# A change to a kernel

A Trainium2 kernel in raw Bass. Each change is traced through the code before it is run; then its result is given, and at the end why.

## The inputs

From the reference program:

~~~python
D_MODEL = 1024
BATCH = 1
SEQ = 512
DEPTH = 1
CTX_LEN = 256
GRID_W = 64
ATTN_HEADS = 8
ATTN_KV_HEADS = 2
ATTN_GROUP = ATTN_HEADS // ATTN_KV_HEADS
HEAD_DIM = 128
ROPE_AXIS_DIM = HEAD_DIM // 2
ROPE_THETA = 10000.0
Q_BLOCK = 128
GDN_HEADS = 8
GDN_DK = 128
GDN_DV = 128
GDN_CHUNK = 64
SHORT_CONV = 3
D_FF = 2816
FFN_CONV = 3
NORM_EPS = 1e-6
ATTN_Q_W = ATTN_HEADS * HEAD_DIM
ATTN_KV_W = ATTN_KV_HEADS * HEAD_DIM
GDN_QK_W = GDN_HEADS * GDN_DK
GDN_V_W = GDN_HEADS * GDN_DV
GDN_CONV_W = 2 * GDN_QK_W + GDN_V_W
IN_SPLITS = (ATTN_KV_W, ATTN_KV_W, GDN_CONV_W, 2 * GDN_HEADS, 2 * GDN_HEADS, ATTN_Q_W, GDN_V_W, 2 * D_MODEL)
CTX_COLS = 2 * ATTN_KV_W + GDN_CONV_W + 4 * GDN_HEADS
IN_COLS = CTX_COLS + ATTN_Q_W + GDN_V_W + 2 * D_MODEL
DEPTH_2 = 2
CHUNK = 64
D_MIX = D_MODEL
POOL_WIDTH = D_MIX // 4
DIFF_WIDTH = D_MIX // 2
GLA_WIDTH = D_MIX // 4
POOL_WINDOWS = (2, 4, 8, 16)
POOL_GROUPS = len(POOL_WINDOWS)
POOL_GDIM = POOL_WIDTH // POOL_GROUPS
EPS = 1e-6
def setup_inputs(seed=0):
    out = dict(first_inputs(seed))
    for name, value in second_inputs(seed + 1).items():
        if name != "x":
            out[name + "_2"] = value
    return out
def setup_inputs(seed=0):
    import zlib
    import numpy as np
    out = dict(_drawn_inputs(seed))
    spreads = {}
    factors = {'q_norm_w': 8.0,
     'k_norm_w': 8.0,
     'gdn_norm_w': 5.855,
     'ffn_conv_b': 4.752,
     'diff_lq2_2': 5.708,
     'gla_b_gate_2': 3.51,
     'gla_norm_g_2': 3.23}
    for name, (base, spread) in spreads.items():
        noise = np.random.default_rng([zlib.crc32(name.encode()), seed]).standard_normal(out[name].shape)
        drawn = base * np.exp(spread * noise) if base else spread * noise
        out[name] = jnp.asarray(drawn.astype(out[name].dtype))
    for name, factor in factors.items():
        out[name] = (out[name] * factor).astype(out[name].dtype)
    return out
~~~

## The kernel

This version passes the check below. Parts that the changes do not touch are left out, as marked.

~~~python
from contextlib import ExitStack, nullcontext
import concourse.bass as bass
import numpy as np
from concourse import mybir
F32 = mybir.dt.float32
F32R = mybir.dt.float32r
ALU = mybir.AluOpType
ACT = mybir.ActivationFunctionType
AX_X = mybir.AxisListType.X
P = 128
D = 1024
KD = D // P
LAT, CTX = 512, 256
TOK = LAT + CTX
TT, TL = TOK // P, LAT // P
EPS = 1e-6
HD = 128
HEADS, KV_HEADS = 8, 2
GROUP = HEADS // KV_HEADS
GH = 8
FF = 2816
KF = FF // P
GRID_W = 64
# ... lines 24 to 26 left out
DEPTH2 = 2
FF2 = 4096
KF2 = FF2 // P
DH2 = 4
GLA_C = 64
NCH = LAT // GLA_C
RING = 4
# ... lines 34 to 39 left out
    at = 0
# ... lines 41 to 50 left out
    at = 0
# ... lines 52 to 99 left out
    row, col = np.floor(tok / GRID_W), tok % GRID_W
# ... lines 101 to 106 left out
        self.sem, self.base, self.total = sem, 0, 0
    def one(self):
        self.total += 1
        return self.sem, 1
    def dma(self):
        self.total += 16
        return self.sem, 16
    def at(self, n):
        return self.sem, self.base + n
def build(nc, t_vecs, t_mats, t_tabs, t_rope, t_x, t_w, out):
    with ExitStack() as top:
        signals = {}
        def sig(name):
            if name not in signals:
                signals[name] = Signal(top.enter_context(nc.semaphore(name)))
            return signals[name]
        joint = []
        def stage_block():
            return nullcontext(joint[-1]) if joint else nc.Block()
        def stage_end():
            for s in signals.values():
                s.base = s.total
        taken = {}
        def sb(ctx, name, *shape):
            taken[name] = taken.get(name, 0) + 1
            name = name if taken[name] == 1 else f"{name}_{taken[name]}"
            return ctx.enter_context(nc.sbuf_tensor(name, [P, *shape], F32))
        def sbr(ctx, name, *shape):
            taken[name] = taken.get(name, 0) + 1
            name = name if taken[name] == 1 else f"{name}_{taken[name]}"
            return ctx.enter_context(nc.sbuf_tensor(name, [P, *shape], F32R))
# ... lines 138 to 147 left out
        mod = sb(top, "mod", 48, 2)
        ps = top.enter_context(nc.psum_tensor("ps", [P, 8, 512], F32))
        def vec(name, i=0, n=1):
            return vecs[:, VEC[name] + i:VEC[name] + i + n]
        def tab(name, i=0, n=P):
            return tabs[:, TAB[name] + i:TAB[name] + i + n]
        ident, ones = tab("ident"), tab("ones")
        units, whole = [], []
        def add(name, split=True):
# ... lines 157 to 165 left out
        for layer in range(DEPTH2):
# ... lines 167 to 174 left out
            for name in ("in2", "out2", "mlp1a", "mlp2a", "mlp1b", "mlp2b"):
                add(f"{name}_{layer}")
        n_split = [n - sum(whole[:n]) for n in range(len(units))]
# ... lines 178 to 185 stand in the diff
                if m >= 0 and whole[m]:
# ... lines 187 to 198 left out
        def split_hi(act, j):
            for n, slot, width in ready_to_split("hi", j):
                act.wait_ge(loaded[n % RING], 16 * (n // RING + 1))
                if n >= 2:
                    act.wait_ge(unit_used.sem, n - 1)
                nc.scalar.copy(w_hi[:, slot, 0:width], ring[:, n % RING, 0:width]).then_inc(*hi_ok.one())
        def split_lo(dve, j):
            for n, slot, width in ready_to_split("lo", j):
                dve.wait_ge(hi_ok.sem, n_split[n] + 1)
                if n >= 2:
                    dve.wait_ge(unit_used.sem, n - 1)
                nc.vector.tensor_tensor(w_lo[:, slot, 0:width], ring[:, n % RING, 0:width],
                                        as_f32(w_hi[:, slot, 0:width]), ALU.subtract).then_inc(*lo_ok.one())
        def unit(pe):
            n = at["used"]
            at["used"] += 1
            if whole[n]:
                pe.wait_ge(loaded[n % RING], 16 * (n // RING + 1))
                return ring[:, n % RING, :]
            pe.wait_ge(lo_ok.sem, n_split[n] + 1)
            return w_hi[:, n_split[n] % 2, :], w_lo[:, n_split[n] % 2, :]
        def pair(n):
            return ps[:, 2 * (n % 4):2 * (n % 4) + 2, :].rearrange("p b n -> p (b n)")
        def product(pe, w, src, dst, n_tok, k0=0, nk=KD, start=True, stop=True):
# ... lines 223 to 230 left out
        def product_tok(pe, w, src, dst_of, n_tiles, cols, k0=0, nk=KD, start=True, stop=True):
# ... lines 232 to 287 left out
                def _(pool):
                    nc.gpsimd.memset(cs[:], 0.0).then_inc(*cleared.one())
# ... lines 290 to 345 left out
        def norm_steps(ctx, src, dst, n_tok, scale_of, shift_of=None, summed=False):
# ... lines 347 to 355 left out
            def norm_act(act):
                if not summed:
                    for k in range(KD):
# ... lines 359 to 365 stand in the diff
                if split:
# ... lines 367 to 383 left out
            def norm_dve(dve):
# ... lines 385 to 398 left out
                for k in range(KD):
                    if split and k > 1:
                        dve.wait_ge(*low.at(np_ * (k - 1)))
                    for p, (a, b) in enumerate(parts):
                        y = sq[:, k % 2, a:b] if split else dst[:, k, a:b]
                        nc.vector.scalar_tensor_tensor(
                            out=y, in0=src[:, k, a:b], scalar=scale_of(k, p),
                            in1=root[:, a:b], op0=ALU.mult, op1=ALU.mult).then_inc(*scaled.one())
                    if split and k >= 1:
                        low_parts(k - 1)
# ... lines 409 to 418 stand in the diff
        def stage_norm(src, dst, n_tok, *args, store=None, **kwargs):
            scaled, stored = sig("norm_scaled"), sig("norm_stored")
# ... lines 421 to 424 left out
                    def _(sp):
                        stream_weights(sp, 0)
                        if store is not None:
                            for k in range(KD):
                                sp.wait_ge(*scaled.at(k + 1))
                                sp.dma_start(store[k], dst[:, k, :]).then_inc(*stored.dma())
                            sp.wait_ge(*stored.at(16 * KD))
                    @block.scalar
                    def _(act):
                        norm_act(act)
                    @block.tensor
                    def _(pe):
                        norm_pe(pe)
                    @block.vector
                    def _(dve):
                        norm_dve(dve)
# ... lines 441 to 459 left out
                    def _(sp):
                        sp.dma_start(rope[:], t_rope).then_inc(*rope_in.dma())
                        stream_weights(sp, 2 + n_items)
# ... lines 463 to 600 left out
                    def _(sp):
                        per = n_rest // HEADS
                        for h in range(HEADS):
                            stream_weights(sp, per * (h + 1))
                            sp.wait_ge(*o_ok.at(h + 1))
                            sp.dma_start(spill[h], o[:, h % 2, :]).then_inc(*spilled[h % 2].dma())
                        for c in range(2):
                            sp.wait_ge(*spilled[c].at(8 * HEADS))
# ... lines 609 to 720 left out
                    def _(sp):
                        stream_weights(sp, n_items + 1, ahead=0)
                        for k in range(KD):
                            sp.wait_ge(*whole_ok.at(k + 1))
                            sp.dma_start(spill[k], hw[:, k % 2, :]).then_inc(*spilled[k % 2].dma())
                        for c in range(2):
                            sp.wait_ge(*spilled[c].at(8 * KD))
                    @block.gpsimd
                    def _(pool):
                        nc.gpsimd.memset(cb[:], 0.0).then_inc(*pad_ok.one())
                        for k in range(KD):
                            if k >= 2:
                                pool.wait_ge(*spilled[k % 2].at(16 * (k // 2)))
                            nc.gpsimd.tensor_tensor(hw[:, k % 2, :], as_f32(h[0][:, k, 0:LAT]),
                                                    as_f32(h[1][:, k, 0:LAT]), ALU.add).then_inc(*whole_ok.one())
# ... lines 736 to 864 left out
        def stage_gdn(q, kk, v, beta, log_a, o_tok):
# ... lines 866 to 882 left out
            G, STEPS, CS = 4, TT, CTX // P
# ... lines 884 to 955 left out
                    def _(sp):
                        sp.wait_ge(*pD.at(n_of(STEPS - 1, G - 1)))
                        sp.wait_ge(*pY5.at(d_of(STEPS - 1, 1)))
                        stream_weights(sp, 0)
# ... lines 960 to 1252 left out
                        def part(name, g):
                            return lambda h: buf[name][:, g, h * P:(h + 1) * P]
# ... lines 1255 to 1439 left out
        def stage_gdn_out(h, o_tok, gdn, attn, y, mats, spill_h, spill_attn):
# ... lines 1441 to 1445 left out
            with ExitStack() as s:
# ... lines 1447 to 1450 left out
                with stage_block() as block:
# ... lines 1452 to 1505 left out
                    def _(dve):
# ... lines 1507 to 1523 left out
                        for n in range(GH):
# ... lines 1525 to 1533 left out
                            nc.vector.tensor_tensor(gdn[1][:, n, :], go[:, n % 2, :], as_f32(gdn[0][:, n, :]),
                                                    ALU.subtract).then_inc(*low.one())
                            dve.wait_ge(*a_hi.at(n + 1))
# ... lines 1537 to 1546 stand in the diff
                        stream_weights(sp, 4 * KD)
# ... lines 1548 to 1574 left out
                    def _(dve):
                        split_lo(dve, 1)
                        for n in range(2 * KD):
# ... lines 1578 to 1583 stand in the diff
                                                    ALU.mult).then_inc(*prod_ok.one())
                            if n % 2:
                                dve.wait_ge(*prod_ok.at(n + 1))
# ... lines 1587 to 1631 stand in the diff
                    @block.gpsimd
                    def _(pool):
                        for n in range(1, KD - 1):
                            for i in range(n_sums):
                                pool.wait_ge(*sq_ok.at(n * n_sums + i + 1))
                                if n > 1:
                                    pool.wait_ge(*add_ok.at((n - 2) * n_sums + i + 1))
                                nc.gpsimd.tensor_tensor(acc[:, i, :], acc[:, i, :], sq[:, i, n % 2, :],
# ... lines 1640 to 1649 stand in the diff
                                if n > 2:
# ... lines 1651 to 1656 stand in the diff
                                                 scale=split[1](n)).then_inc(*x_hi.one())
                        for n in range(KD):
                            if n > 0:
# ... lines 1660 to 1671 stand in the diff
                            dve.wait_ge(*x_hi.at(n + 1))
# ... lines 1673 to 1689 stand in the diff
                            if gain_of is None:
                                nc.vector.tensor_tensor(x[:, n, :], x[:, n, :], ps[:, n % 4, :],
                                                        ALU.add).then_inc(*done.one())
                            else:
                                nc.vector.scalar_tensor_tensor(out=x[:, n, :], in0=ps[:, n % 4, :],
                                                               scalar=gain_of(n), in1=x[:, n, :], op0=ALU.mult,
# ... lines 1696 to 1701 stand in the diff
                                                  sig("silu_done"), sig("up_done"))
            pad_ok, gain_ok = sig("pad_zero"), sig("merge_prod")
            n_items = 2 * KF
            with ExitStack() as s:
# ... lines 1706 to 1708 left out
                hi_done, lo_done = sig("mid_hi"), sig("mid_lo")
# ... lines 1710 to 1718 stand in the diff
                            pool.wait_ge(*conv_ok.at(2 * j + 2))
                            val = cv[:, (2 * j + 1) % 4, :]
                            nc.gpsimd.tensor_tensor(val, cv[:, (2 * j) % 4, :], val, ALU.mult).then_inc(*done.one())
                    @block.tensor
                    def _(pe):
# ... lines 1724 to 1738 stand in the diff
                            nc.scalar.copy(mid[0][:, j, :], cv[:, (2 * j + 1) % 4, :]).then_inc(*hi_done.one())
# ... lines 1740 to 1754 left out
                    def _(dve):
                        norm_dve(dve)
                        split_lo(dve, 1)
                        nc.vector.tensor_tensor(gain2[:], vec("final", 0, KD), vec("norm1", 0, KD),
                                                ALU.mult).then_inc(*gain_ok.one())
# ... lines 1760 to 1763 left out
                        for n in range(n_items):
# ... lines 1765 to 1780 left out
                            nc.vector.scalar_tensor_tensor(out=y, in0=x[:, 2:2 + LAT], scalar=vecs[:, c + 2:c + 3],
                                                           in1=y, op0=ALU.mult,
                                                           op1=ALU.add).then_inc(*conv_ok.one())
                            if n % 2 == 0 and n >= 4:
                                low(n // 2 - 2)
# ... lines 1786 to 1793 stand in the diff
                    [(kind, h) for h in range(DH2) for kind in ("dk", "dq")] + [("pin", i) for i in range(2)] + \
# ... lines 1795 to 1810 left out
            pv_ok, o_ok, sq_ok = sig("pv_done"), sig("pv_evac"), sig("qk_sq")
            lam_ok, lame_ok, lams_ok = sig("lam_dve"), sig("lam_exp"), sig("lam_sum")
# ... lines 1813 to 1818 stand in the diff
                return n if n < 3 else (n - HEAD) % 2
# ... lines 1820 to 1827 left out
# ... lines 1828 to 1844 stand in the diff
# ... lines 1845 to 1862 left out
                with stage_block() as block:
                    @block.sync
                    def _(sp):
# ... lines 1866 to 1871 stand in the diff
# ... lines 1872 to 1886 left out
# ... lines 1887 to 1892 stand in the diff
                            if k1 == KD:
                                mm.then_inc(*unit_used.one())
# ... lines 1895 to 1976 left out
                        def pool_mix(tile):
                            c = (2 + 2 * layer + tile) * P
                            pe.wait_ge(*l_ok.at(6 + 4 * tile))
# ... lines 1980 to 1986 stand in the diff
                                                 stop=True).then_inc(*lams_ok.one())
                        pe.wait_ge(*rs_ok.at(1))
# ... lines 1989 to 2058 left out
                                head_back((s - 3) // 2)
# ... lines 2060 to 2067 stand in the diff
                                                 bias=tab("eps", 0, 1)).then_inc(*root_ok.one())
# ... lines 2069 to 2145 left out
                        for s in range(SLOTS):
# ... lines 2147 to 2182 left out
                            if s % 2 == 0 and s > 0:
                                h = (s - 2) // 2
# ... lines 2185 to 2192 stand in the diff
                        lv = vec("lam", 4 * layer, 4).rearrange("p (m w) -> p w m", w=2)
# ... lines 2194 to 2320 left out
                        for s in range(SLOTS):
# ... lines 2322 to 2343 left out
                            if s == 0:
                                dve.wait_ge(*d_ok.at(23))
# ... lines 2346 to 2358 stand in the diff
            with ExitStack() as s:
                r = sb(s, "relu", 2, LAT)
                r2 = sb(s, "relu_sq", 2, LAT)
# ... lines 2362 to 2380 stand in the diff
                            act.wait_ge(*evac.at(n + 1))
# ... lines 2382 to 2384 left out
                    def _(dve):
# ... lines 2386 to 2390 left out
                        for n in range(n_tiles):
# ... lines 2392 to 2399 left out
                            dve.wait_ge(*squared.at(n + 1))
# ... lines 2401 to 2406 stand in the diff
        def spill(name):
            return nc.dram_tensor(name, (KD, P, LAT), F32, kind="Internal").ap()
        def split_pair(ctx, name, *shape):
            return sbr(ctx, name + "_hi", *shape), sbr(ctx, name + "_lo", *shape)
        spill_h, spill_attn = spill("spill_h"), spill("spill_attn")
        with ExitStack() as s:
# ... lines 2413 to 2428 left out
                stage_gdn(gq_, gk_, gv_, beta, log_a, o_tok)
# ... lines 2430 to 2471 stand in the diff
    out = []
# ... lines 2473 to 2487 left out
    def put(name, a, at=0):
# ... lines 2489 to 2502 left out
    mats = np.zeros((P, 6 * P), f32)
# ... lines 2504 to 2522 left out
    mod = _units(i["w_mod"][0], 2 * P, 4)
# ... lines 2524 to 2538 left out
        p_in, dq, dk, dv, gq, gk, gv, gr, gg = [w[:, o[n]:o[n + 1]] for n in range(9)]
# ... lines 2540 to 2544 left out
        for s, half in enumerate("ab"):
# ... lines 2546 to 2572 left out
~~~

## The check

Each version is built for the chip and then run in the instruction-level simulator with its race detector on. The run must end, and the outputs must be finite and agree with the reference within bounds. A version can fail by a data race, a semaphore race, a deadlock, NaN or inf, wrong values, a read of memory that it has not written, or a refusal by the build. The simulator fills memory that was never written with NaN and refuses most reads of bytes that still belong to an earlier tile.

## Change 1, to the kernel above

~~~diff
--- before.py
+++ after.py
@@ -178,8 +178,8 @@
         loaded = [top.enter_context(nc.semaphore(f"unit_loaded{s}")) for s in range(RING)]
         unit_used, hi_ok, lo_ok = sig("unit_used"), sig("w_hi_made"), sig("w_lo_made")
         at = {"issued": 0, "used": 0, "hi": 0, "lo": 0}
-        def stream_weights(sp, n_stage, ahead=RING):
-            at["stage_end"] = unit_used.base + max(n_stage, 1) - (0 if ahead else 1)
+        def stream_weights(sp, n_stage, ahead=RING, beyond=0):
+            at["stage_end"] = unit_used.base + max(n_stage, 1) - (0 if ahead else 1) + beyond
             last = min(at["used"] + n_stage + ahead, len(units))
             for n in range(at["issued"], last):
                 m = n - RING
@@ -359,7 +359,7 @@
                         if k > 1:
                             act.wait_ge(*sum_ok.at(k - 1))
                         nc.scalar.activation(sq[:, k % 2, :], src[:, k, 0:n_tok], ACT.Square).then_inc(*sq_ok.one())
-                    act.wait_ge(*sum_ok.at(KD))
+                act.wait_ge(*sum_ok.at(0 if summed else KD))
                 nc.scalar.activation(root[:], acc[:, 0:n_tok], ACT.Sqrt, scale=1.0 / D,
                                      bias=tab("eps", 0, 1)).then_inc(*root_ok.one())
                 split_hi(act, 1)
@@ -409,10 +409,10 @@
                 if split:
                     low_parts(KD - 1)
             return norm_act, norm_pe, norm_dve
-        def product_of_norm(pe, w, src, dst):
+        def product_of_norm(pe, w, src, dst, first=1):
             low = sig("norm_low")
             for k in range(KD):
-                pe.wait_ge(*low.at(k + 1))
+                pe.wait_ge(*low.at(k + first))
                 mm = product(pe, tuple(p[:, k * P:(k + 1) * P] for p in w), src, dst, LAT, k0=k, nk=1,
                              start=k == 0, stop=k == KD - 1)
             return mm
@@ -1537,10 +1537,9 @@
                             nc.vector.tensor_tensor(attn[1][:, n, :], y[:, n, :], as_f32(attn[0][:, n, :]),
                                                     ALU.subtract).then_inc(*a_lo.one())
             stage_end()
-        def stage_merge(h, attn, gdn, y):
+        def stage_merge(h, attn, gdn, y, gate):
             gate_ok, prod_ok, done = sig("merge_gate"), sig("merge_prod"), sig("merged")
             with ExitStack() as s:
-                gate = sb(s, "merge_gates", 2, LAT)
                 with stage_block() as block:
                     @block.sync
                     def _(sp):
@@ -1578,6 +1577,8 @@
                             split_lo(dve, 2 * n + 2)
                             dve.wait_ge(*gate_ok.at(n + 1))
                             split_lo(dve, 2 * n + 3)
+                            if n == 2 * KD - 1:
+                                continue
                             dve.wait_ge(*unit_used.at(2 * n + 2))
                             dst = y[:, n // 2, :] if n % 2 == 0 else gate[:, 1, :]
                             nc.vector.tensor_tensor(dst, gate[:, n % 2, :], ps[:, 2 + n % 2, :],
@@ -1587,45 +1588,68 @@
                                 nc.vector.tensor_tensor(y[:, n // 2, :], y[:, n // 2, :], gate[:, 1, :],
                                                         ALU.add).then_inc(*done.one())
             stage_end()
-        def stage_project(src, x, nk, gain_of=None, load=None, sums=True, split=None, first_gain=None):
+        def last_merge(y, gate):
+            prod_ok, done = sig("merge_prod"), sig("merged")
+            def on_vector(dve):
+                dve.wait_ge(*unit_used.at(0))
+                nc.vector.tensor_tensor(gate[:, 1, :], gate[:, 1, :], ps[:, 3, :], ALU.mult).then_inc(*prod_ok.one())
+                dve.wait_ge(*prod_ok.at(1))
+                nc.vector.tensor_tensor(y[:, KD - 1, :], y[:, KD - 1, :], gate[:, 1, :], ALU.add).then_inc(*done.one())
+            def ready(k):
+                return done.at(1) if k == KD - 1 else done.at(k + 2 - KD)
+            return list(range(KD)), ready, lambda: unit_used.at(-2), None, on_vector
+        def stage_project(src, x, nk, gain_of=None, load=None, sums=True, split=None, first_gain=None, arrival=None,
+                          scaled_to=None):
             sq_ok, sum_ok, add_ok = sig("norm_sq"), sig("norm_sum"), sig("o_ss")
             done, high, low = sig("gemm_evac"), sig("src_hi"), sig("src_lo")
             x_hi, x_lo = sig("norm_hi"), sig("norm_low")
             per = -(-nk // 8)
-            given = isinstance(src, tuple)
+            given = arrival is None
+            if not given:
+                order, ready, src_free, late_act, late_dve = arrival
             n_sums = 0 if not sums else 1 if first_gain is None else 2
             with ExitStack() as s:
+                xs = src if given else (sbr(s, "src_hi_buf", nk, LAT), sbr(s, "src_lo_buf", nk, LAT))
                 sq = sb(s, "project_sq", 2, 2, LAT)
                 acc = sb(s, "project_acc", 2, LAT)
-                xs = src if given else (sbr(s, "src_hi_buf", nk, LAT), sbr(s, "src_lo_buf", nk, LAT))
                 with stage_block() as block:
                     @block.sync
                     def _(sp):
                         if load is not None:
                             for k in range(KD):
                                 sp.dma_start(x[:, k, :], load[k][:, 0:LAT]).then_inc(*norm_in[k].dma())
-                        stream_weights(sp, KD * per)
+                        stream_weights(sp, KD * per, beyond=1)
                     @block.tensor
                     def _(pe):
                         for n in range(KD):
-                            if n > 3:
-                                pe.wait_ge(*done.at(n - 3))
+                            pe.wait_ge(*done.at(n - 3 if given else max(n - 3, 0)))
                             for u in range(per):
                                 w = unit(pe)
+                                if given and n == 0:
+                                    pe.wait_ge(*sig("mid_lo").at(min(8 * u + 8, nk) - nk))
                                 if given or n:
                                     mm = product(pe, w, xs, ps[:, n % 4, :], LAT, k0=8 * u,
                                                  nk=min(8, nk - 8 * u), start=u == 0, stop=u == per - 1)
                                 else:
-                                    for k in range(nk):
-                                        pe.wait_ge(*low.at(k + 1))
+                                    for i, k in enumerate(order):
+                                        pe.wait_ge(*low.at(i + 1))
                                         mm = product(pe, tuple(p[:, k * P:(k + 1) * P] for p in w), xs,
-                                                     ps[:, 0, :], LAT, k0=k, nk=1, start=k == 0,
-                                                     stop=k == nk - 1)
+                                                     ps[:, 0, :], LAT, k0=k, nk=1, start=i == 0,
+                                                     stop=i == nk - 1)
                                 mm.then_inc(*unit_used.one())
-                        for i in range(n_sums):
+                        if scaled_to is not None:
+                            pe.wait_ge(*add_ok.at(KD - 2))
+                            pe.wait_ge(*sq_ok.at(KD))
+                            for t in range(TL):
+                                c = slice(t * P, (t + 1) * P)
+                                nc.tensor.matmul(ps[:, 4, t:t + 1], acc[:, 0, c], ones[:, 0:1], start=True, stop=False)
+                                mm = nc.tensor.matmul(ps[:, 4, t:t + 1], sq[:, 0, (KD - 1) % 2, c], ones[:, 0:1],
+                                                      start=False, stop=True)
+                            mm.then_inc(*sum_ok.one())
+                        for i in range(n_sums if scaled_to is None else 0):
                             pe.wait_ge(*add_ok.at((KD - 2) * n_sums))
                             nc.tensor.matmul(ps[:, 4 + i, :], ones, acc[:, i, :], start=True, stop=False)
-                        for i in range(n_sums):
+                        for i in range(n_sums if scaled_to is None else 0):
                             pe.wait_ge(*sq_ok.at((KD - 1) * n_sums + i + 1))
                             nc.tensor.matmul(ps[:, 4 + i, :], ones, sq[:, i, (KD - 1) % 2, :], start=False,
                                              stop=True).then_inc(*sum_ok.one())
@@ -1640,10 +1664,16 @@
                                                         ALU.add).then_inc(*add_ok.one())
                     @block.scalar
                     def _(act):
+                        if not given:
+                            act.wait_ge(*src_free())
+                            for i, k in enumerate(order):
+                                if i == nk - 1:
+                                    if late_act is not None:
+                                        late_act(act)
+                                    split_hi(act, 1)
+                                act.wait_ge(*ready(k))
+                                nc.scalar.copy(xs[0][:, k, :], src[:, k, :]).then_inc(*high.one())
                         split_hi(act, 1)
-                        if not given:
-                            for k in range(nk):
-                                nc.scalar.copy(xs[0][:, k, :], src[:, k, :]).then_inc(*high.one())
                         def squares(n):
                             act.wait_ge(*done.at(n + 1))
                             for i in range(n_sums):
@@ -1651,6 +1681,10 @@
                                     act.wait_ge(*add_ok.at((n - 3) * n_sums + i + 1))
                                 nc.scalar.activation(sq[:, i, n % 2, :] if n else acc[:, i, :], x[:, n, :], ACT.Square,
                                                      scale=first_gain(n) if i else 1.0).then_inc(*sq_ok.one())
+                        def scaled_part(n):
+                            act.wait_ge(*done.at(n + 1))
+                            nc.scalar.activation(scaled_to[:, n, :], x[:, n, :], ACT.Copy,
+                                                 scale=vec("final2", n)).then_inc(*x_hi.one())
                         def high_part(n):
                             act.wait_ge(*done.at(n + 1))
                             nc.scalar.activation(split[0][0][:, n, :], x[:, n, :], ACT.Copy,
@@ -1660,12 +1694,18 @@
                                 if split is not None:
                                     high_part(n - 1)
                                 squares(n - 1)
+                                if scaled_to is not None:
+                                    scaled_part(n - 1)
                             for u in range(per):
                                 act.wait_ge(*unit_used.at(per * n + u + 1))
-                                split_hi(act, per * n + u + 2)
+                                if per * n + u + 1 < KD * per:
+                                    split_hi(act, per * n + u + 2)
                         if split is not None:
                             high_part(KD - 1)
                         squares(KD - 1)
+                        if scaled_to is not None:
+                            scaled_part(KD - 1)
+                        split_hi(act, KD * per + 1)
                     @block.vector
                     def _(dve):
                         def low_part(n):
@@ -1673,17 +1713,21 @@
                             nc.vector.scalar_tensor_tensor(out=split[0][1][:, n, :], in0=x[:, n, :], scalar=split[1](n),
                                                            in1=as_f32(split[0][0][:, n, :]), op0=ALU.mult,
                                                            op1=ALU.subtract).then_inc(*x_lo.one())
-                        split_lo(dve, 1)
                         if not given:
-                            for k in range(nk):
-                                dve.wait_ge(*high.at(k + 1))
+                            for i, k in enumerate(order):
+                                if i == nk - 1:
+                                    late_dve(dve)
+                                    split_lo(dve, 1)
+                                dve.wait_ge(*high.at(i + 1))
                                 nc.vector.tensor_tensor(xs[1][:, k, :], src[:, k, :], as_f32(xs[0][:, k, :]),
                                                         ALU.subtract).then_inc(*low.one())
+                        split_lo(dve, 1)
                         for n in range(KD):
                             if load is not None:
                                 dve.wait_ge(*norm_in[n].at(16))
                             for u in range(per):
-                                split_lo(dve, per * n + u + 2)
+                                if per * n + u + 1 < KD * per:
+                                    split_lo(dve, per * n + u + 2)
                                 if u == 0 and n > 0 and split is not None:
                                     low_part(n - 1)
                             dve.wait_ge(*unit_used.at(per * (n + 1)))
@@ -1696,6 +1740,7 @@
                                                                op1=ALU.add).then_inc(*done.one())
                         if split is not None:
                             low_part(KD - 1)
+                        split_lo(dve, KD * per + 1)
             stage_end()
         def stage_up(h, mid, norm, gain2):
             evac, taps, conv_ok, silu_ok, done = (sig("gemm_evac"), sig("conv_tap"), sig("conv_done"),
@@ -1710,9 +1755,10 @@
                 with stage_block() as block:
                     @block.sync
                     def _(sp):
-                        stream_weights(sp, n_items)
+                        stream_weights(sp, n_items, beyond=1)
                     @block.gpsimd
                     def _(pool):
+                        pool.wait_ge(*unit_used.at(0))
                         nc.gpsimd.memset(cb[:], 0.0).then_inc(*pad_ok.one())
                         for j in range(KF):
                             pool.wait_ge(*silu_ok.at(j + 1))
@@ -1724,15 +1770,14 @@
                         norm_pe(pe)
                         for n in range(n_items):
                             w = unit(pe)
-                            if n > 3:
-                                pe.wait_ge(*evac.at(n - 3))
+                            pe.wait_ge(*evac.at(n - 3))
                             mm = product(pe, w, h, ps[:, n % 4, :], LAT) if n else \
                                 product_of_norm(pe, w, h, ps[:, 0, :])
                             mm.then_inc(*unit_used.one())
                     @block.scalar
                     def _(act):
+                        norm_act(act)
                         act.wait_ge(*pad_ok.at(1))
-                        norm_act(act)
                         split_hi(act, 1)
                         def high(j):
                             act.wait_ge(*done.at(j + 1))
@@ -1786,8 +1831,9 @@
                         low(KF - 2)
                         low(KF - 1)
             stage_end()
-        def root_of_sum(bank, dst, root_ok):
-            nc.scalar.activation(dst[:], ps[:, bank, :], ACT.Sqrt, scale=1.0 / D,
+        def root_of_sum(act, bank, dst, root_ok):
+            act.wait_ge(*sig("norm_sum").at(0))
+            nc.scalar.activation(dst, ps[:, bank, :], ACT.Sqrt, scale=1.0 / D,
                                  bias=tab("eps", 0, 1)).then_inc(*root_ok.one())
         def stage_mixer(layer, u, x, first_gain, rstd, mats, mix):
             kinds = [("gg", 0), ("gk", 0), ("gq", 0)] + [("gv", i) for i in range(2)] + [("dv", i) for i in range(4)] + \
@@ -1813,6 +1859,11 @@
             hroot_ok, hrs_ok, hn_ok = sig("qk_root"), sig("qk_rstd"), sig("qk_normed")
             back_ok, back_evac = sig("o_tr"), sig("back_evac")
             scan_ok, silu_ok, done = sig("conv_done"), sig("silu_done"), sig("merged")
+            def gated(p, silu_done, back_done, done):
+                nc.vector.wait_ge(*silu_done)
+                nc.vector.wait_ge(*back_done)
+                nc.vector.tensor_tensor(mix[:, 6 + p, :], mix[:, 6 + p, :], gr[:, p, :],
+                                        ALU.mult).then_inc(*done.one())
             def feature(n):
                 return n if n < 3 else n - 6
             def bank(n):
@@ -1828,17 +1879,18 @@
             def both_scores(i):
                 return ps[:, 4 + 2 * (i % 2):6 + 2 * (i % 2), 0:(i % TL + 1) * P]
             with ExitStack() as s:
+                dq, dk, dv = sb(s, "diff_q", DH2, LAT), sb(s, "diff_k", DH2, LAT), sb(s, "diff_v", TL, DH2 * P)
                 gq, gk, gg = sb(s, "gla_q", LAT), sb(s, "gla_k", LAT), sb(s, "gla_g", LAT)
-                gv, gr = sb(s, "gla_v", TL, 256), sb(s, "gla_r", 2, LAT)
-                dq, dk, dv = sb(s, "diff_q", DH2, LAT), sb(s, "diff_k", DH2, LAT), sb(s, "diff_v", TL, DH2 * P)
-                cs_ = sb(s, "pool_csum", 2, 16 + LAT)
-                pw = sb(s, "pool_mean", 2, LAT)
+                gv = sb(s, "gla_v", TL, 256)
                 xg = sb(s, "gla_x", 3, LAT)
                 bc, ex = sb(s, "gla_cum", LAT), sb(s, "gla_exp", LAT)
                 kt = sb(s, "gla_kend_tok", TL, P)
                 at_ = sb(s, "gla_att", TL, 4, P)
                 st = sb(s, "gla_state", NCH, 64)
                 gss = sb(s, "gla_sums", 16)
+                cs_ = sb(s, "pool_csum", 2, 16 + LAT)
+                pw = sb(s, "pool_mean", 2, LAT)
+                gr = sb(s, "gla_r", 2, LAT)
                 pr = sb(s, "diff_probs", 2, 2, LAT)
                 pt = sb(s, "diff_probsT", 2, LAT)
                 o = sb(s, "diff_o", 2, TL, P)
@@ -1866,6 +1918,7 @@
                         stream_weights(sp, n_units)
                     @block.gpsimd
                     def _(pool):
+                        pool.wait_ge(*unit_used.at(0))
                         nc.gpsimd.memset(cs_[:, :, 0:16], 0.0).then_inc(*l_ok.one())
                         nc.gpsimd.memset(st[:, 0, :], 0.0).then_inc(*l_ok.one())
                         for tile in range(2):
@@ -1887,6 +1940,8 @@
                     def _(pe):
                         def part(w, n, k0, k1):
                             for k in range(k0, k1):
+                                if n == 0:
+                                    pe.wait_ge(*sig("norm_low").at(k + 1 - KD))
                                 for wi, xi in ((0, 0), (0, 1), (1, 0)):
                                     mm = nc.tensor.matmul(ps[:, bank(n), :], w[wi][:, k * P:(k + 1) * P], u[xi][:, k, :],
                                                           start=k == wi == xi == 0, stop=k == KD - 1 and wi == 1)
@@ -1980,7 +2035,9 @@
                             pe.wait_ge(*backs["turn"])
                             back(nc.tensor.matmul(ps[:, 2, :], mats[:, c:c + P], pw[:, tile, :], start=True, stop=True))
                         for n in range(3):
-                            part(unit(pe), n, 0, KD)
+                            w = unit(pe)
+                            pe.wait_ge(*evac.at(n - 3))
+                            part(w, n, 0, KD)
                             if n == 0:
                                 pe.wait_ge(*lam_ok.at(1))
                                 nc.tensor.matmul(ps[:, 7, 0:2], ones, lam[:, 0:2], start=True,
@@ -2060,8 +2117,7 @@
                     @block.scalar
                     def _(act):
                         split_hi(act, 1)
-                        nc.scalar.activation(rstd[:] if first_gain is None else first, ps[:, 4, :], ACT.Sqrt,
-                                             scale=1.0 / D, bias=tab("eps", 0, 1)).then_inc(*root_ok.one())
+                        root_of_sum(act, 4, rstd[:] if first_gain is None else first, root_ok)
                         if first_gain is not None:
                             act.wait_ge(*mid_ok.at(2))
                             nc.scalar.activation(rstd[:], second, ACT.Sqrt, scale=1.0 / D,
@@ -2185,8 +2241,6 @@
                                 act.wait_ge(*sq_ok.at(TL * (h + 1)))
                                 nc.scalar.activation(oss[:, TL * h:TL * h + TL], oss[:, TL * h:TL * h + TL], ACT.Sqrt,
                                                      bias=tab("eps", 0, 1)).then_inc(*hroot_ok.one())
-                        act.wait_ge(*evac.at(feature(n_units - 1) + 1))
-                        nc.scalar.activation(gr[:, 1, :], gr[:, 1, :], ACT.Silu).then_inc(*silu_ok.one())
                     @block.vector
                     def _(dve):
                         split_lo(dve, 1)
@@ -2346,13 +2400,23 @@
                                 nc.vector.tensor_tensor(by_head(og), by_head(og),
                                                         gss[:].unsqueeze(2).to_broadcast([P, 16, 64]),
                                                         ALU.mult).then_inc(*d_ok.one())
-                        scaled(n_units - 1)
-                        for p in range(2):
-                            dve.wait_ge(*silu_ok.at(p + 1))
-                            dve.wait_ge(*back_evac.at(BACK_OF_GLA[p]))
-                            nc.vector.tensor_tensor(mix[:, 6 + p, :], mix[:, 6 + p, :], gr[:, p, :],
-                                                    ALU.mult).then_inc(*done.one())
+                        gated(0, silu_ok.at(1), back_evac.at(BACK_OF_GLA[0]), done)
             stage_end()
+            last_ok = sig("merge_prod")
+            def on_scalar(act):
+                act.wait_ge(*last_ok.at(1))
+                nc.scalar.activation(gr[:, 1, :], gr[:, 1, :], ACT.Silu).then_inc(*silu_ok.one())
+            def on_vector(dve):
+                dve.wait_ge(*unit_used.at(0))
+                nc.vector.tensor_tensor(gr[:, 1, :], ps[:, bank(n_units - 1), :], rstd[:],
+                                        ALU.mult).then_inc(*last_ok.one())
+                gated(1, silu_ok.at(1), back_evac.at(BACK_OF_GLA[1] - 8), done)
+            def ready(k):
+                if k >= 6:
+                    return done.at(k - 6)
+                n = BACK_OF_POOL[k] if k < 2 else BACK_OF_HEAD[k - 2]
+                return back_evac.at(n - 8)
+            return [2, 3, 4, 6, 0, 1, 5, 7], ready, lambda: pv_ok.at(0), on_scalar, on_vector
         def stage_mlp1(z, mid, n_tiles, rstd, fresh):
             evac, high, squared, low = sig("gemm_evac"), sig("mid_hi"), sig("qk_sq"), sig("mid_lo")
             root_ok, rs_ok = sig("norm_root"), sig("norm_rstd")
@@ -2362,19 +2426,20 @@
                 with stage_block() as block:
                     @block.sync
                     def _(sp):
-                        stream_weights(sp, n_tiles)
+                        stream_weights(sp, n_tiles, beyond=1)
                     @block.tensor
                     def _(pe):
                         for n in range(n_tiles):
                             w = unit(pe)
-                            if n > 3:
-                                pe.wait_ge(*evac.at(n - 3))
-                            product(pe, w, z, ps[:, n % 4, :], LAT).then_inc(*unit_used.one())
+                            pe.wait_ge(*evac.at(n - 3))
+                            mm = product_of_norm(pe, w, z, ps[:, 0, :], 1 - KD) if fresh and n == 0 else \
+                                product(pe, w, z, ps[:, n % 4, :], LAT)
+                            mm.then_inc(*unit_used.one())
                     @block.scalar
                     def _(act):
                         split_hi(act, 1)
                         if fresh:
-                            root_of_sum(4, rstd, root_ok)
+                            root_of_sum(act, 4, rstd[:], root_ok)
                         for n in range(n_tiles):
                             act.wait_ge(*unit_used.at(n + 1))
                             split_hi(act, n + 2)
@@ -2401,6 +2466,55 @@
                             dve.wait_ge(*high.at(n + 1))
                             nc.vector.tensor_tensor(mid[1][:, n, :], r2[:, n % 2, :], as_f32(mid[0][:, n, :]),
                                                     ALU.subtract).then_inc(*low.one())
+            stage_end()
+        def stage_final(y, store):
+            sum_ok, root_ok, rs_ok, row_ok, copied = (sig("norm_sum"), sig("norm_root"), sig("norm_rstd"),
+                                                      sig("gate_turned"), sig("gate_evac"))
+            done, done_pool, stored = sig("norm_scaled"), sig("x_normed"), sig("norm_stored")
+            on_pool = (2, 4, 6)
+            with ExitStack() as s:
+                r = sb(s, "final_rstd", TL)
+                row = sb(s, "final_row", LAT)
+                with stage_block() as block:
+                    @block.sync
+                    def _(sp):
+                        stream_weights(sp, 0)
+                        for k in range(KD):
+                            if k in on_pool:
+                                sp.wait_ge(*done_pool.at(on_pool.index(k) + 1))
+                            else:
+                                sp.wait_ge(*done.at(k + 1 - sum(j < k for j in on_pool)))
+                            sp.dma_start(store[k], y[:, k, :]).then_inc(*stored.dma())
+                        sp.wait_ge(*stored.at(16 * KD))
+                    @block.scalar
+                    def _(act):
+                        act.wait_ge(*sum_ok.at(0))
+                        nc.scalar.activation(r[:], ps[:, 4, 0:TL], ACT.Sqrt, scale=1.0 / D,
+                                             bias=tab("eps", 0, 1)).then_inc(*root_ok.one())
+                        act.wait_ge(*row_ok.at(1))
+                        nc.scalar.copy(row[:], ps[:, 5, :]).then_inc(*copied.one())
+                    @block.tensor
+                    def _(pe):
+                        pe.wait_ge(*rs_ok.at(1))
+                        for t in range(TL):
+                            mm = nc.tensor.matmul(ps[:, 5, t * P:(t + 1) * P], r[:, t:t + 1].to_broadcast([P, P]), ident,
+                                                  start=True, stop=True)
+                        mm.then_inc(*row_ok.one())
+                    @block.vector
+                    def _(dve):
+                        dve.wait_ge(*root_ok.at(1))
+                        nc.vector.reciprocal(r[:], r[:]).then_inc(*rs_ok.one())
+                        dve.wait_ge(*row_ok.at(1))
+                        for k in range(KD):
+                            if k not in on_pool:
+                                nc.vector.tensor_tensor(y[:, k, :], y[:, k, :], ps[:, 5, :],
+                                                        ALU.mult).then_inc(*done.one())
+                    @block.gpsimd
+                    def _(pool):
+                        pool.wait_ge(*copied.at(1))
+                        for k in on_pool:
+                            nc.gpsimd.tensor_tensor(y[:, k, :], y[:, k, :], row[:],
+                                                    ALU.mult).then_inc(*done_pool.one())
             stage_end()
         def lat_mod(j):
             return lambda k, part: mod[:, j * KD + k, part:part + 1]
@@ -2430,42 +2544,46 @@
             mats = sb(s, "mats", 6 * P)
             with ExitStack() as s2:
                 y = sb(s2, "y", KD, LAT)
+                gate = sb(s2, "merge_gates", 2, LAT)
                 with ExitStack() as s3:
+                    attn = split_pair(s3, "attn_back", KD, LAT)
                     h = split_pair(s3, "h_lat", KD, LAT)
-                    attn = split_pair(s3, "attn_back", KD, LAT)
                     gdn = split_pair(s3, "gdn_o", GH, LAT)
                     stage_gdn_out(h, o_tok, gdn, attn, y, mats, spill_h, spill_attn)
-                    stage_merge(h, attn, gdn, y)
+                    joint.append(s.enter_context(nc.Block()))
+                    stage_merge(h, attn, gdn, y, gate)
                 x = o_tok[:].rearrange("p t n -> p (t n)").rearrange("p (k n) -> p k n", k=KD)
-                stage_project(y, x, KD, gain_of=lambda n: mod[:, 2 * KD + n, 0:1], load=t_x)
+                stage_project(y, x, KD, gain_of=lambda n: mod[:, 2 * KD + n, 0:1], load=t_x,
+                              arrival=last_merge(y, gate))
             normed = ExitStack()
             u = far_pair(normed, "u", KD, LAT)
             rstd = sb(s, "rstd", LAT)
             gain2 = sb(s, "final_norm1", KD)
             with ExitStack() as s2:
                 mid = split_pair(s2, "mid", KF, LAT)
-                with nc.Block() as up_down:
-                    joint.append(up_down)
-                    stage_up(u, mid, (x, u, LAT, lat_mod(4), lat_mod(3)), gain2)
-                    stage_project(mid, x, KF, gain_of=lambda n: mod[:, 5 * KD + n, 0:1],
-                                  split=(u, lambda n: gain2[:, n:n + 1]), first_gain=lambda n: vec("final", n))
-                    joint.pop()
+                stage_up(u, mid, (x, u, LAT, lat_mod(4), lat_mod(3)), gain2)
+                stage_project(mid, x, KF, gain_of=lambda n: mod[:, 5 * KD + n, 0:1],
+                              split=(u, lambda n: gain2[:, n:n + 1]), first_gain=lambda n: vec("final", n))
             for layer in range(DEPTH2):
                 with ExitStack() as s2:
                     mix = sb(s2, "mix", KD, LAT)
-                    stage_mixer(layer, u, x, (lambda n: vec("final", n)) if layer == 0 else None, rstd, mats, mix)
+                    arrival = stage_mixer(layer, u, x, (lambda n: vec("final", n)) if layer == 0 else None, rstd, mats,
+                                          mix)
                     normed.close()
                     u = far_pair(normed, "u", KD, LAT)
-                    stage_project(mix, x, KD, split=(u, lambda n: vec("norm2", KD * layer + n)))
+                    stage_project(mix, x, KD, split=(u, lambda n: vec("norm2", KD * layer + n)), arrival=arrival)
                 with ExitStack() as s2:
                     mid = split_pair(s2, "mid2", KF2 // 2, LAT)
-                    for half in range(2):
-                        stage_mlp1(u, mid, KF2 // 2, rstd, fresh=half == 0)
-                        ahead = half == 1 and layer + 1 < DEPTH2
-                        stage_project(mid, x, KF2 // 2, sums=half == 1,
-                                      split=(u, lambda n: vec("norm1", KD * (layer + 1) + n)) if ahead else None)
-            normed.close()
-            stage_norm(x, x, LAT, lambda k, part: vec("final2", k), summed=True, store=out)
+                    stage_mlp1(u, mid, KF2 // 2, rstd, fresh=True)
+                    stage_project(mid, x, KF2 // 2, sums=False)
+                    stage_mlp1(u, mid, KF2 // 2, rstd, fresh=False)
+                    if layer + 1 < DEPTH2:
+                        stage_project(mid, x, KF2 // 2, split=(u, lambda n: vec("norm1", KD * (layer + 1) + n)))
+                    else:
+                        normed.close()
+                        y = sb(s2, "x_scaled", KD, LAT)
+                        stage_project(mid, x, KF2 // 2, scaled_to=y)
+                        stage_final(y, out)
         assert at["used"] == len(units)
 def _units(w, cols=P, kt=8):
     k, n = w.shape
~~~

### Trace

1. The hunks in diff order:
   - `stream_weights` gains `beyond`, which moves `at["stage_end"]`.
   - `norm_act` waits `sum_ok.at(0)` when `summed`.
   - `product_of_norm` gains `first`.
   - `stage_merge` takes `gate` from outside and skips its last product; `last_merge` does it inside the next project (bank 3, `y`).
   - `stage_project` gains `arrival` and `scaled_to`, allocates `xs` first, waits `mid_lo`, and changes its split order.
   - `stage_up`: Pool waits `unit_used.at(0)`; PE waits `evac.at(n - 3)` always.
   - `root_of_sum` waits `norm_sum.at(0)`.
   - `stage_mixer` reorders its buffers, adds a Pool wait, a `norm_low` wait and `evac` waits, and defers the last unit's scale, silu and gate.
   - `stage_mlp1` waits `evac.at(n - 3)` and uses `product_of_norm` when fresh.
   - `stage_final` is new.
   - The driver opens one `joint` block before `stage_merge`, so every later stage runs without a barrier.

2. Consequence of the joint block: `stage_block()` returns `nullcontext(joint[-1])` from `stage_merge` on. Buffers freed by an `ExitStack` are reused at once, so each reuse needs a semaphore. `at(0)` after `stage_end()` means every increment of that signal so far.

3. Merge to first project. Does `src_hi_buf` land on live data? From the base of `y`: `y` 16384, `gate` 4096, then `attn` 32768, `h` 32768, `gdn`. `xs` takes `attn`'s 32768 bytes. `src_free` is `unit_used.at(-2)`: all but the last two of 32 units. Trip n=15 makes the `gate[:, 1, :]` product, the odd kind, while `y`'s even kind ended at n=14; taking the even kind as `attn` (the PE lines are left out), that operand is free. `sq` and `acc` lie over `h` and are written after `done.at(1)`, past unit 32. Bank 3 is read by `late_dve`, before the eighth `low`, and PE needs `low.at(8)` before n=3. This closes.

4. PSUM rotation between stages. A project has 8 evacuations in banks n%4; the next `mlp1` has n=0 waiting `evac.at(-3)`, the fifth evacuation, which is n=4 in bank 0. Then n=1 waits the sixth (bank 1), n=3 waits the eighth (bank 3). The mixer's first three units wait likewise on banks 0, 1 and 2. `mlp1` to project: 16 tiles end on bank 3 and the same offsets fit. Closed.

5. Mixer to project. Does PE overwrite the last unit's bank before `on_vector` reads it? PE starts `ps[:, 0, :]` after `low.at(1)`, while the read comes at i=7. The bank is `(n - HEAD) % 2`, and `HEAD` is in left-out lines. The listed kinds are 3+2+4+8+2, and with two `gr` make 21; if heads start at 9, n=20 gives bank 1, which PE touches only after `low.at(8)`. That suggests no clash, and nothing printed contradicts it. `xs` over `dq`, `dk`, `dv`: `pv_ok.at(0)` covers their last use by PE. `ready(7)` is `done.at(1)`, incremented once by `gated(1, ...)`.

6. Operands of `mlp1` and the mixer. `u` is awaited through `norm_low.at(k + 1 - KD)`, whose latest 8 increments are the project's `low_part`. `mid` reuse in the second half: ACT and DVE both waited every `unit_used` of the preceding project. Closed.

7. Pool at the head of `stage_up`: `cb` follows `mid` (2 x 45056 bytes), so it starts beyond 90112. The first project's `acc` ends at 16384+4096+32768+8192+4096 = 65536 from about the same base. No overlap with anything read after `unit_used.at(0)`.

8. Pool at the head of `stage_mixer`: `pool.wait_ge(*unit_used.at(0))`, then `memset(cs_[:, :, 0:16])` and `memset(st[:, 0, :])`. Which bytes are these, and who may still read them? Offsets from the base shared by `mix` and `mid2`:
   - `mix` to 16384, `dq` to 24576, `dk` to 32768, `dv` to 40960, `gq`, `gk`, `gg` to 47104, `gv` to 51200.
   - `xg` to 57344, `bc` and `ex` to 61440, `kt` to 63488, `at_` to 71680, `st` to 73728, `gss` to 73792.
   - `cs_` from 73792; its first 16 columns fill 73792 to 73856.

9. What precedes it. Layer 0: the project on `mid` puts `sq` at 90112 and `acc` at 98304, so the memsets fall in `mid`, whose readers are the counted units. That layer is covered. Layer 1: the project before is `stage_project(mid, x, KF2 // 2, split=...)` on `mid2`, 2 x 32768 = 65536 bytes. `sq` is 65536 to 73728, `acc` 73728 to 77824, so `acc[:, 0, :]` is 73728 to 75776. The memset of `cs_[:, 0, 0:16]` lies inside it. `st[:, 0, :]` at 71680 falls in `sq[:, 1]`, unused because `n_sums` is 1.

10. Is the last read of `acc[:, 0, :]` ordered before that memset? `sums` is true and `scaled_to` is None, so PE, after its eighth unit's `mm.then_inc(*unit_used.one())`, runs `pe.wait_ge(*add_ok.at((KD - 2) * n_sums))` and `nc.tensor.matmul(ps[:, 4 + i, :], ones, acc[:, i, :], ...)`. Pool's sixth add makes `add_ok` reach 6; Pool's next instruction is the mixer's wait on `unit_used.at(0)`, met by the eighth unit. Both the read and the memset thus become ready on the same two events. PE signals the read's end only by `norm_sum`, which Pool does not await. The Trainium skill's overview says engines run in parallel and synchronise only through semaphores, so nothing orders the pair.

11. Could another line protect it? The `norm_sum` waits in `root_of_sum` and `norm_act` are on ACT; neither stands before Pool's memset. The mixer's Pool lines are printed in full up to it. `u` comes from `far_pair`, whose lines are left out; its name places it at the far end, and `mix` and `mid2` both open directly after `gain2`, so the base is common.

12. `stage_final`: `norm_sum.at(0)` guards bank 4; with `ident` as moving operand, `r` broadcast gives r[n] in each row of bank 5; Pool reads the SBUF copy `row`, not PSUM. `y` overlays `mlp1`'s `relu` buffers, but `scaled_part` waits `done`, which DVE raises after using them. It closes.

13. Weighing: most handoffs hold. The one in steps 8 to 10 does not: at the start of layer 1's mixer a Pool write and a PE read of the same 64 bytes of `acc` are unordered on every schedule. A race detector should report it before wrong values matter. The remaining doubt is the allocator's placement and the left-out `HEAD`, which could only add a second clash. The forecast is a data race.

Verdict before the run: it fails with a data race (chance of passing: 17 in 100).

### Result

The version failed with a data race.

~~~text
RaceCondition: Single-core race (core 0)
WRITE(pool_csum_2) without proper synchronization with prior op READ(project_acc_5) which is PE instruction #11959, but this WRITE is only synchronized with PE instructions through #11958.
Prior Instruction I-21176 :  PE Matmult wait:S[o_ss]>=32 out=[dt.float32@ps_set+2048:[[4096, 128], [1, 512]]] in=[dt.float32@project_acc_5_set:[[1024, 128], [1, 512]], dt.float32@tabs_set+4:[[3140, 128], [1, 128]]] start_tensor_calc=True stop_tensor_calc=False tile_size=(128, 128) tile_position=(0, 0) 
Current Instruction I-21430 :  PL Memset wait:S[unit_used]>=294 out=[dt.float32@pool_csum_2_set:[[1056, 128], [528, 2], [1, 16]]] mode=Const constant=0  update:S[gla_pool]++1
~~~

## Trying a fix

Steps 8 to 10 found this fault. `pool_csum_2` is layer 1's `cs_`. Pool's memset waits only for `unit_used` >= 294, covering PE through #11958; `project_acc_5` is read by #11959. The repair must await `norm_sum`, raised after that read.

~~~diff
--- before.py
+++ after.py
@@ -1919,5 +1919,5 @@
                     @block.gpsimd
                     def _(pool):
-                        pool.wait_ge(*unit_used.at(0))
+                        pool.wait_ge(*sig("norm_sum").at(0))
                         nc.gpsimd.memset(cs_[:, :, 0:16], 0.0).then_inc(*l_ok.one())
                         nc.gpsimd.memset(st[:, 0, :], 0.0).then_inc(*l_ok.one())
~~~

The final `norm_sum` increment follows both the product units and the reads of `acc` and `sq` on PE, so the new wait covers the old one too. Both projects before a mixer raise it, and PE needs only Pool's earlier adds, so no cycle arises. The remaining risk is a hidden fault in layer 1's mixer, the last project or `stage_final`; their printed handoffs appear ordered. Chance of passing: 84 in 100.

The patched version failed with a data race.

~~~text
PsumBankConflict: PSUM bank conflict (core 0): Activation READ(ps) and the earlier DVE READ(ps) both use PSUM bank 5, partitions 0-31, and nothing orders them: the earlier instruction is DVE instruction #1913 and engine Activation is only synchronized with DVE instructions through #1908. Two engines may not access one 2048-byte PSUM bank within the same 32-partition quadrant at the same time, reads included and whether or not their bytes overlap (here partitions 0-127 on DVE and 0-127 on Activation): the bank is one single-ported RAM per partition and the hardware does not arbitrate. On trn2 the NEFF runs to completion and NRT reports TRAINIUM_NC_ERROR_TYPE_PSUM_COLLISION (NRT_EXEC_COMPLETED_WITH_ERR, code 1004), a colliding read can return corrupted data and a colliding Activation or DVE write is mostly dropped; measured for every pairing of a PE write, an Activation read or write and a DVE read or write in one block, clean across quadrants and across banks. Order the two with a semaphore wait, or put them on different banks. (neuron-cc's scheduler fences such pairs, in a pass conco
~~~

### A second try, on top of the first

The first race no longer shows; one it hid does. The message, cut at its end, pairs an Activation read of PSUM bank 5 with earlier DVE read #1913, while Activation is synchronised with DVE only through #1908. This likely is `stage_final`: reciprocal #1908 raises `rs_ok`, PE writes bank 5 and raises `row_ok`, then `nc.scalar.copy(row[:], ps[:, 5, :])` and five DVE products, #1909 to #1913, start on that one event. Step 12 checked only Pool's use of the SBUF copy. The change's `dve.wait_ge(*row_ok.at(1))` orders PE before DVE, but not Activation against DVE. DVE must await `copied`, which follows `row_ok`; making Activation wait for the products would delay the row that Pool needs. No other printed new handoff lets both engines read one bank this way.

~~~diff
--- before.py
+++ after.py
@@ -2505,5 +2505,5 @@
                         dve.wait_ge(*root_ok.at(1))
                         nc.vector.reciprocal(r[:], r[:]).then_inc(*rs_ok.one())
-                        dve.wait_ge(*row_ok.at(1))
+                        dve.wait_ge(*copied.at(1))
                         for k in range(KD):
                             if k not in on_pool:
~~~

`copied` rises when Activation's read of bank 5 completes, so every DVE product follows both that read and PE's write. Activation needs only `root_ok`'s predecessor and `row_ok`, never a DVE product, so no cycle forms; the count stays one for both waiters. Pool reads `row` from SBUF. What remains is the store and the numerical comparison, plus the chance that the truncated message points at a left-out mixer line instead. Chance of passing: 88 in 100.

The patched version passed the check.

The second run bears out the bank 5 reading, and the pass leaves no left-out mixer line to blame. The first forecast's "their printed handoffs appear ordered" was false: `stage_final` held that clash. The patched version, not run on a chip, cures both faults. It gives up the overlap of Activation's copy with DVE's products, and Pool's start before the sum. `stage_up`'s `cb` memset has the same narrow wait and rests on placement; the first patch was run alone, the second was not.

## Why change 1 failed

The rule of the first fault: a wait on a count raised by an engine's compute instructions covers that engine's compute up to the increment, not what it issues afterwards. It comes from the code and from the overview page of the Trainium skill, by which engines synchronise only through semaphores. PE raises `unit_used` for the project's sixteenth and last unit (`nk` is 16, so `per` is 2), then reads `acc`. The kernel before the change gave the mixer its own `nc.Block()`, and `cs_` lay at 55296, within `mid2`. On a chip, a memset that wins would zero 16 columns of the partial sum of squares (not run).

The rule of the second: two engines may not access one PSUM bank in one quadrant at once, reads included, as the skill's PSUM page states. Two waits on `row_ok` order each reader after PE and neither against the other. Before the change the last stage was `stage_norm`, whose DVE products read `root` from SBUF. Where the two reads meet, a chip raises an error and can return wrong data to the readers.

The trace in hindsight. The forecast of a data race was right, and steps 8 to 10 decided it.

Step 10 miscounts the units: with `per` equal to 2, PE raises `unit_used` sixteen times in that project, so the sum follows the sixteenth unit and not the eighth; the ordering argument stands. Step 5 lists too little under `xs`: it runs from 16384 to 49152, so it also covers `gq`, `gk`, `gg` and half of `gv`, whose last uses the step did not check.

Step 12 is false in "It closes", as the first try's run showed. The step kept Pool off PSUM and did not compare ACT's copy with DVE's products, which read the same bank after the same wait. Step 13 left room for a second clash through placement or `HEAD`; it came from printed lines instead.

Steps 5 (`HEAD` taken as 9, last use of `dq`, `dk`, `dv`), 3 (merge operands), 7 (`cb` placement) and 11 (`far_pair`) rested on left-out lines. The first result settles step 11's shared base. The patched version's pass shows no clash at the others, though the value of `HEAD` stays unseen.

To carry over. When stages are merged into one block and buffers are reordered, compute which freed bytes each early write lands on, and check that its wait covers the last reader, here a matmul issued after the counted unit. Where one event releases two engines, check that they do not touch the same PSUM bank in the same quadrant at once, even to read it.
